# A change to a kernel

A Trainium2 kernel in raw Bass. Each change is traced through the code before it is run; then its result is given, and at the end why.

## The inputs

From the reference program:

~~~python
D_MODEL = 1024
BATCH = 1
SEQ = 512
DEPTH = 2
DEC_BATCH = 8
DEC_SEQ = 1
PAST_LEN = 4096
PAGE_SIZE = 128
N_MIXERS = 2
N_A_LAYERS = (DEPTH + 1) // 2
N_B_LAYERS = DEPTH // 2
D_CONV = D_MODEL
CONV_A_W = 3
D_RNN = D_MODEL
N_RG_BLOCKS = 8
RG_BLOCK = D_RNN // N_RG_BLOCKS
CONV_B_W = 4
RG_C = 8.0
N_GROUPS = 4
EXP_PER_GROUP = 8
N_EXPERTS = N_GROUPS * EXP_PER_GROUP
TOP_K = 2
D_EXPERT = 512
MOE_BLOCK = 128
ALPHA = (2.0 * DEPTH) ** 0.25
BETA = (8.0 * DEPTH) ** -0.25
LN_EPS = 1e-5
kernel_name = "hybrid_shortconv_rglru_hmoe_step"
~~~

The reference program's inputs, by name, type and shape:

~~~text
x_prompt: float32 [1, 512, 1024]
x_sample: float32 [8, 1, 1024]
state_conv_a: float32 [1, 8, 2, 1024]
state_conv_b: float32 [1, 8, 3, 1024]
state_h: float32 [1, 8, 1024]
a_w_in: float32 [1, 1024, 3072]
a_conv_w: float32 [1, 3, 1024]
a_w_out: float32 [1, 1024, 1024]
b_w_in: float32 [1, 1024, 2048]
b_conv_w: float32 [1, 4, 1024]
b_conv_b: float32 [1, 1024]
b_gate_a_w: float32 [1, 8, 128, 128]
b_gate_a_b: float32 [1, 1024]
b_gate_x_w: float32 [1, 8, 128, 128]
b_gate_x_b: float32 [1, 1024]
b_lambda: float32 [1, 1024]
b_w_out: float32 [1, 1024, 1024]
ln1_g: float32 [2, 1024]
ln1_b: float32 [2, 1024]
ln2_g: float32 [2, 1024]
ln2_b: float32 [2, 1024]
moe_w_group: float32 [2, 1024, 4]
moe_w_expert: float32 [2, 1024, 32]
moe_w_gate: float32 [2, 32, 1024, 512]
moe_w_up: float32 [2, 32, 1024, 512]
moe_w_down: float32 [2, 32, 512, 1024]
~~~

## The kernel

This version passes the check below. Parts that the changes do not touch are left out, as marked.

~~~python
from contextlib import ExitStack
import concourse.bass as bass
from concourse import mybir
F32 = mybir.dt.float32
BF16 = mybir.dt.bfloat16
I32 = mybir.dt.int32
ALU = mybir.AluOpType
ACT = mybir.ActivationFunctionType
AX = mybir.AxisListType.X
P = 128
D = 1024
KT = D // P
SEQ = 512
DEC = 8
T = SEQ + DEC
TT = 104
NT = T // TT
# ... lines 18 to 32 left out
ROWS = 64
CAP = ROWS
Q = ROWS // 2
# ... lines 36 to 48 left out
R_H = R_SB + DEC * (WB - 1)
R_WB = R_H + DEC
R_BB = R_WB + WB
R_GA = R_BB + 1
R_GX = R_GA + 1
R_LAM = R_GX + 1
R_G1 = R_LAM + 1
R_B1 = R_G1 + DEPTH
R_G2 = R_B1 + DEPTH
R_B2 = R_G2 + DEPTH
NROW = R_B2 + DEPTH
U_IN = (KT, KT // 2 + 1)
U_OUT = 2
POS_IN = (0, U_IN[0] + U_OUT + 3 * NE)
POS_OUT = (POS_IN[0] + U_IN[0], POS_IN[1] + U_IN[1])
POS_EXP = (POS_OUT[0] + U_OUT, POS_OUT[1] + U_OUT)
OUT_BUFS = 3
IN_BUFS = 2
SUMS, TURN_END, SPREAD = 3, 4, 22
SUM_BANK = (5, 0)
ON_TENSOR = ((0, 1, 1, 1, 1), (0, 1, 2, 2, 2))
TURN_BANKS = ((4, 7), (2, 3))
FIRST_WARM = 2
# ... lines 72 to 77 stand in the diff
CHOSEN = tuple(range(TURN_END + 1, SPREAD + 2, 2))
SPLIT = [p + u for p in POS_EXP for u in range(3)]
UNITS = [(c, j) for c in range(0, KT, 2) for j in (1, 2, 0)][1:]
TURNING = (4, 5, 3)
FIXED = (None, 6, 7, 0, 1, 2)
FREED_BY = (None, 1, 2, 4, 5, 6)
KH = KT // 2
PLAIN = 2
SMALL_LOADS = 4
W3 = KT * 3 * P
def part_bank(u, i):
    return TURNING[-u % 3] if i == 0 else TURNING[(1 - u) % 3] if i == 6 else FIXED[i]
DENSE = U_IN[0] + U_OUT
CYCLE = ((2, 3, 4, 5, 6, 7, 0, 1, 8, 9), (0, 1, 8, 9, 2, 5, 6, 3, 4, 7))
SCRATCH = ((0, 1), (5, 6, 7))
ROOM = ((6, 6, 6, 6, 6, 6, 8, 8, 9, 10), (1, 2, 3, 4, 5, 6, 7, 8, 9, 9))
def ring_slot(pos):
    if pos < DENSE:
        return pos
    l = int(pos >= POS_EXP[1])
    return CYCLE[l][(pos - POS_EXP[l]) % RING]
EARLY = [(q, i) for i in (1, 5) for q in range(KT // 2)]
LATE = [(q, i) for q in range(KT // 2) for i in (6, 7, 4)] + [(q, i) for q in range(KT // 2) for i in (3, 2)]
# ... lines 101 to 121 left out
def gathered(e):
    return 16 * sum(x not in CHOSEN for x in range(e, 0, -IN_BUFS))
def gates_before(l):
    return l * (NE + 2 * KT)
def chosen_before(l, e):
    return l * len(CHOSEN) + sum(x < e for x in CHOSEN)
# ... lines 128 to 134 left out
def build(nc, a, outs):
    y_prompt, y_sample, na_p, na_s, nb_p, nb_s, nh_p, nh_s = outs
    with ExitStack() as ctx:
        def sb(name, shape, dt=F32):
            return ctx.enter_context(nc.sbuf_tensor(name, shape, dt))
        def sem(name):
            return ctx.enter_context(nc.semaphore(name))
# ... lines 142 to 149 left out
        C = sb("C", [P, NT * D + TT])
        feat = sb("feat", [P, KT, NROW])
        wr = sb("wr", [P, KT, NC + 2])
        wsq = sb("wsq", [P, NC + 2])
        gb = sb("gb", [P, 2 * DEPTH, KT])
        ident = sb("ident", [P, P])
# ... lines 156 to 158 left out
        before = sb("before", [TT, TT], BF16)
        ones = sb("ones", [TT, TT], BF16)
        iota = sb("iota", [TT, NBLK], BF16)
        slotno = sb("slotno", [TT, ROWS], BF16)
# ... lines 163 to 175 left out
        stat = sb("stat", [TT, 8, NT])
        ps = ctx.enter_context(nc.psum_tensor("ps", [P, 8, 512], F32))
# ... lines 178 to 185 left out
        xk = [C[:TT, i * D:(i + 1) * D] for i in range(NT)]
        sq, sq_sum = (C[:, T:2 * T], C[:, 4 * T:5 * T]), C[:, 0:T]
        wb = C[:, 2 * T:2 * T + KT * NC].rearrange("p (k c) -> p k c", k=KT)
        csum = C[:, 2 * T + KT * NC:2 * T + (KT + 2) * NC].rearrange("p (a c) -> p a c", a=2)
        lT = C[:NC + 2, 3 * T:4 * T]
        def logit_rows(hf):
            return ps[hf * (P // 2):hf * (P // 2) + NC + 2, 6, :HALF]
# ... lines 193 to 209 left out
        lg = route([TT, NT, NC])
        gl, el = lg[:, :, :GROUPS], lg[:, :, GROUPS:]
# ... lines 212 to 234 left out
        lgm = rowover.rearrange("p a b -> p (a b)")[:, :NT * NC].rearrange("p (i c) -> p i c", i=NT)
# ... lines 236 to 239 left out
        slots0 = rowover[:, :NT, :]
# ... lines 241 to 275 left out
        rows0, rows1 = xg[0][:, :D // 2], xg[1][:, :D // 2]
        xgT = A[:, 3 * D:3 * D + KT * ROWS].rearrange("p (k t) -> p k t", k=KT)
        gated = A[:, 2 * D:2 * D + FH]
        hidT = A[:, 2 * D + FH:2 * D + FH + FT * ROWS]
        yo = [A[:, 3 * D + KT * ROWS:4 * D], Bt[:, 7 * 512:8 * 512], A[:, 2 * D + 512:3 * D]]
# ... lines 281 to 292 left out
        L = range(DEPTH)
        mm_in = [sem(f"mm_in{l}") for l in L]
        mm_gate = sem("mm_gate")
        ev_a = [sem(f"ev_a{l}") for l in L]
        ev_b = [sem(f"ev_b{l}") for l in L]
        h_done = [sem(f"h_done{l}") for l in L]
        xc_done = sem("xc_done")
        lam_ok = sem("lam_ok")
        pad_ok = sem("pad_ok")
        sig_ok = sem("sig_ok")
        act_gate = sem("act_gate")
        gelu_in = sem("gelu_in")
        piece_ok = sem("piece_ok")
        sq_in = sem("sq_in")
        sum_ok = sem("sum_ok")
        st_mm = sem("st_mm")
        st_sb = sem("st_sb")
        out_mm = sem("out_mm")
        bc_mm = sem("bc_mm")
        bc_ok = sem("bc_ok")
        gb_in = sem("gb_in")
        zT_done = sem("zT_done")
        zsq_ok = sem("zsq_ok")
        zsum_ok = sem("zsum_ok")
# ... lines 317 to 322 stand in the diff
        x1_out = sem("x1_out")
        mean_ok = sem("mean_ok")
        dev_ok = sem("dev_ok")
        sq2_ok = sem("sq2_ok")
        turned1 = sem("turned1")
        turned2 = sem("turned2")
        xT_dve = sem("xT_dve")
        xT_act = sem("xT_act")
        final_out = sem("final_out")
        g_mul = sem("g_mul")
        v_mul = [sem(f"v_mul{l}") for l in L]
        var_ok = sem("var_ok")
        rstd_ok = sem("rstd_ok")
        x_done = sem("x_done")
        x_done2 = sem("x_done2")
        scaled = sem("scaled")
        logit_mm = sem("logit_mm")
        gaps_ok = sem("gaps_ok")
        exp_ok = sem("exp_ok")
        pick_ok = sem("pick_ok")
        rank_mm = sem("rank_mm")
        expert0_dve = sem("expert0_dve")
        expert0_mm = sem("expert0_mm")
        rows0_ok = sem("rows0_ok")
# ... lines 347 to 351 left out
        t_mm = [sem(f"t_mm{l}") for l in L]
# ... lines 353 to 394 left out
        def router_weights(engine, l):
            for name, lo, hi in (("moe_w_group", 0, GROUPS), ("moe_w_expert", GROUPS, NC)):
                engine.dma_start(wr[:, :, lo:hi], a[name][l].rearrange("(k p) g -> p k g", k=KT)).then_inc(wr_in, 16)
# ... lines 398 to 402 left out
        def _(sp):
# ... lines 404 to 457 left out
            for l in L:
# ... lines 459 to 473 left out
                for u in range(U_OUT):
# ... lines 475 to 477 left out
                    if l == 0 and u == 1:
                        sp.wait_ge(zero_ok, 1)
                        for i in range(NT + 1):
                            n_ = TT if i < NT else P - TT
                            sp.dma_start(rows_dram[i * TT:i * TT + n_].rearrange("t k (h n) -> t (k h) n", h=2),
                                         zeros[:n_].unsqueeze(1).broadcast_to([n_, 2 * TOPK, 512])).then_inc(zero_out, 16)
# ... lines 484 to 505 left out
            sp.dma_start(y_sample[:, 0, :], xk[NT - 1][LAST:]).then_inc(final_out, 16)
        @block.gpsimd
        def _(pool):
            n = [0]
            def step(ins):
                n[0] += 1
                ins.then_inc(pool_c, 1)
                pool.wait_ge(pool_c, n[0])
            step(pool.memset(ident[:, :], 0.0))
            step(pool.memset(before[:, :], 1.0))
            pool.affine_select(out=ident[:, :], in_=ident[:, :], compare_op=ALU.not_equal, fill=1.0,
# ... lines 517 to 523 left out
            pool.memset(wr[:, :, NC:NC + 1], 1.0).then_inc(consts, 1)
            pool.memset(wr[:, :, NC + 1:], 0.0).then_inc(consts, 1)
            pool.memset(wsq[:, :NC + 1], 0.0).then_inc(consts, 1)
            pool.memset(wsq[:, NC + 1:], 1.0).then_inc(consts, 1)
# ... lines 528 to 544 left out
            for l in L:
                for i in range(1, NT, 2):
                    pool.wait_ge(xn_done, 2 * NT * l + i + 1)
                    pool.dma_start(x1_dram[l][i * TT:(i + 1) * TT, :], xk[i]).then_inc(x1_out, 16)
# ... lines 549 to 552 left out
                def gather(e):
                    if e >= IN_BUFS:
                        pool.wait_ge(t_mm[l], e - IN_BUFS + 2)
# ... lines 556 to 565 left out
                for e in range(END + OUT_BUFS + 1):
                    if 0 < e < NE and e not in CHOSEN:
# ... lines 568 to 577 left out
                with pool.If(n_over > 0):
                    pool.wait_ge(t_mm[l], END + 1)
# ... lines 580 to 599 left out
                def normal(i):
                    pool.wait_ge(norm_ok, n2 + i + 1)
                    pool.tensor_scalar(xk[i], xk[i], stat[:, 3, i:i + 1], stat[:, 4, i:i + 1], ALU.mult, ALU.add
# ... lines 603 to 607 left out
        def _(pe):
# ... lines 609 to 614 left out
            def turn_tile(x, banks):
                xv = x.rearrange("r (k p) -> r k p", k=KT)
                for k in range(KT):
                    mm = pe.transpose(ps[:, banks[k // 4], (k % 4) * TT:(k % 4 + 1) * TT], xv[:, k, :],
                                      ident[:TT, :TT])
                return mm
            def warm(n, bank=3):
                for _ in range(n):
                    pe.matmul(ps[:, bank, :P], ident[:, :], ident[:, :], start=True, stop=True)
# ... lines 624 to 687 left out
            for l in L:
# ... lines 689 to 717 left out
                def state_rows():
                    for c in range(KT):
                        mm = pe.transpose(ps[:n_new, STATE_BANK + c // 4, (c % 4) * P:(c % 4 + 1) * P],
                                          new_cols[:, c, :n_new], ident[:, :])
                    mm.then_inc(st_mm, 1)
                def logits(n, free=0):
# ... lines 724 to 727 left out
                    for hf in range(2):
                        mm = pe.matmul(logit_rows(hf), wr[:, m, :], xT[:, m, hf * HALF:(hf + 1) * HALF],
# ... lines 730 to 732 left out
                def turn_token(i):
                    if i >= 3:
                        pe.wait_ge(xn_done, 2 * NT * l + i - 2)
                    for m in range(KT):
                        mm = pe.transpose(ps[:TT, 2 * (i % 3) + m // 4, (m % 4) * P:(m % 4 + 1) * P],
                                          xT[:, m, i * TT:(i + 1) * TT], ident[:, :])
                    mm.then_inc(turned1, 1)
# ... lines 740 to 789 left out
                    pe.wait_ge(piece_ok, 5 * l + 3 + n)
                    out_product(l, *LATE[n], late_at(n), KH - 1, KH).then_inc(out_mm, 1)
                pe.wait_ge(h_done[l], KT)
                for n in range(3, len(LATE)):
                    q, i = LATE[n]
                    bank_free(late_at(n))
                    late_sum(q, i)
                    free = 0
                    if (q, i) == (1, 3):
                        pe.wait_ge(zT_done, KT * l + KT // 2)
                        free = (2, 1)[l]
                    if (q, i) == (2, 3) or (l, q, i) == (1, 0, 3):
                        free = 1
                    out_product(l, q, i, late_at(n), free=free).then_inc(out_mm, 1)
                    if q and i == 7:
                        logits(q - 1)
                    if i == 2:
                        logits(KT // 2 + q - 1)
                logits(KT - 1, free=1)
                for part in range(2):
                    pe.wait_ge((zsum_ok, zsq_ok)[part], (KT - 1 + part) * (l + 1))
                    for hf in range(2):
                        mm = pe.matmul(logit_rows(hf), wsq[:, :],
# ... lines 813 to 826 stand in the diff
                for j in range(NT - 1):
                    mm = pe.matmul(ps[:TT, 7, 256 + j + 1:256 + NT], ones[:, :],
# ... lines 829 to 841 stand in the diff
                          start=True, stop=False)
                for j in range(NT):
                    mm = pe.matmul(ps[:TT, 7, (j + 1) * NE:(NT + 1) * NE].rearrange("p (i e) -> p i e", e=NE), ones[:, :],
# ... lines 845 to 856 stand in the diff
                            pe.wait_ge(hot_ok, 4 * l + c // NT + 1)
                        for h in range(2):
                            mm = pe.matmul(ps[h * ROWS:h * ROWS + Q, 5, :NE], rowhot[:, c, h * Q:(h + 1) * Q],
                                           ohtok[:, c // NT, c % NT, :], start=(c == 0), stop=(c == TOPK * NT - 1))
                    mm.then_inc(idx_mm, 1)
                def sums(at, n_, hot, width, rhs):
                    for c in range(TOPK * NT):
                        for h in range(2):
                            cols = slice(h * Q, (h + 1) * Q) if width == Q else slice(0, ROWS)
                            mm = pe.matmul(ps[h * ROWS:h * ROWS + width, 5, at:at + n_], hot[:, c, cols], rhs(c),
                                           start=(c == 0), stop=(c == TOPK * NT - 1))
                    return mm
                def destinations():
                    pe.wait_ge(hot_ok, 4 * l + 3)
                    sums(64, NE, rowhot, ROWS, lambda c: ohdest[:, c // NT, c % NT, :]).then_inc(idx_mm, 1)
                def overflow_rows():
                    pe.wait_ge(hot_ok, 4 * l + 4)
                    sums(128, OVER, rowover, Q, lambda c: blkhot[:, c, :])
                    sums(192, OVER, rowover, ROWS, lambda c: blkdest[:, c, :]).then_inc(idx_mm, 1)
                def turn_rows(x, done, free=False, ks=range(KT)):
                    xv = x.rearrange("r (p k) -> r k p", k=KT)
                    for k in ks:
                        mm = pe.transpose(ps[:, k // 4, (k % 4) * P:(k % 4 + 1) * P], xv[:, k, :], ident[:, :])
# ... lines 880 to 883 left out
                def choose_rows(e):
                    pe.wait_ge(expert0_dve, chosen_before(l, e) + 2 * (l + 1) + 1)
                    for i in range(NT):
                        xv = xk[i].rearrange("r (p q h b) -> r h q p b", q=2, h=2, b=2)
                        for h in range(2):
                            mm = pe.matmul(ps[h * ROWS:(h + 1) * ROWS, 7, :], slots1[:, i, :], xv[:, h],
# ... lines 890 to 892 left out
                    mm.then_inc(expert0_mm, 1)
                def turn_chosen(e):
                    pe.wait_ge(rows0_ok, chosen_before(l, e) + 2 * (l + 1) + 1)
                    for q in range(2):
                        rv = rows1[:, q * 256:(q + 1) * 256].rearrange("r (p b) -> r b p", b=2)
                        for b in range(2):
                            mm = pe.transpose(ps[:, q, b * P:(b + 1) * P], rv[:, b, :], ident[:, :])
                    mm.then_inc(t_mm[l], 1)
# ... lines 901 to 906 left out
                def project(u, slot, free, first=False, split=False, halves=False):
                    for k in range(KT):
# ... lines 909 to 916 left out
                        for hf in range(2):
                            col = k * FE + hf * FH
                            mm = pe.matmul(ps[hf * ROWS:(hf + 1) * ROWS, (GATE_BANK, 3)[u], :FH],
# ... lines 920 to 927 left out
                def spread_norm(q, g, b):
                    for n_, (r, h, bank) in enumerate(((g, 0, 5), (g, 1, 7), (b, 0, 5), (b, 1, 7))):
                        if n_ >= 2:
                            pe.wait_ge(bc_ok, 4 * q + n_ - 1)
                        for k in range(4):
                            mm = pe.matmul(ps[:TT, bank, k * P:(k + 1) * P],
                                           feat[:, 4 * h + k, r:r + 1].broadcast_to([P, TT]), ident[:, :],
                                           start=True, stop=True)
                        mm.then_inc(bc_mm, 1)
                def turn_hidden(done, free=False):
                    gv = gated.rearrange("r (p k) -> r k p", k=2)
                    for c in range(2):
                        mm = pe.transpose(ps[:, 4, c * P:(c + 1) * P], gv[:, c, :], ident[:, :])
# ... lines 941 to 943 left out
                def down(slot, done, split=False, halves=False):
                    for m in range(FT):
                        if halves:
                            half_in(last_down, 2, m, FT)
                        at = (m % 2) * P + (m // 2) * ROWS
                        for nh in range(2):
                            mm = pe.matmul(ps[nh * ROWS:(nh + 1) * ROWS, 2, :], hidT[:, at:at + ROWS],
# ... lines 951 to 955 left out
                def expert(e, sums_too=False):
# ... lines 957 to 966 left out
                    def next_rows(free, ks=range(KT)):
                        pe.wait_ge(gath[IN_BUFS * l + b], gathered(e + 1))
                        turn_rows(xg[b], t_mm[l], free, ks)
                    if e + 1 in CHOSEN:
# ... lines 971 to 980 left out
                    if e + 1 in CHOSEN:
# ... lines 982 to 993 left out
                def turn_end():
                    pe.wait_ge(end_ok, l + 1)
                    for i in range(NT):
                        for h in range(2):
                            mm = pe.matmul(ps[h * ROWS:(h + 1) * ROWS, 7 - 2 * (i // 4), (i % 4) * TT:(i % 4 + 1) * TT],
                                           hotend[:, i, :], ident[:TT, :TT], start=True, stop=True)
# ... lines 1000 to 1012 left out
                with pe.If(n_over > 0):
                    pe.wait_ge(y_act[l], END)
                    pe.wait_ge(t_sb[l], NE + 1)
                    pe.matmul(ps[:ROWS, 3, :ROWS], ident[:, :ROWS], ident[:, :ROWS], start=True,
                              stop=True).then_inc(v_y[l], 1)
                    with pe.Fori(0, n_over) as o:
                        pe.wait_ge(v_gath[l], o * 16 + 16)
                        pe.matmul(ps[:ROWS, 3, :ROWS], ident[:, :ROWS], ident[:, :ROWS], start=True, stop=True)
# ... lines 1021 to 1043 left out
                def add_end(i):
                    for nh in range(2):
                        r = slice(nh * ROWS, (nh + 1) * ROWS)
# ... lines 1047 to 1057 left out
                for i in range(NT):
# ... lines 1059 to 1062 left out
                    if l == 0:
# ... lines 1064 to 1070 left out
                        turn_tile(xk[i], TURN_BANKS[i % 2]).then_inc(turned2, 1)
# ... lines 1072 to 1077 left out
        def _(act):
            n = [0]
            def step(ins):
                n[0] += 1
                ins.then_inc(act_c, 1)
                act.wait_ge(act_c, n[0])
# ... lines 1084 to 1092 left out
            for c in range(2):
                act.wait_ge(mm_in[0], c + 1)
                act.activation(halves(tmp[c]), banks(c), ACT.Copy).then_inc(ev_a[0], 1)
            for u in range(len(UNITS)):
# ... lines 1097 to 1099 left out
                act.activation(tmp[5][:, (u % 2) * HALF:(u % 2 + 1) * HALF], ps[:, part_bank(u, 0), :HALF], ACT.Copy
# ... lines 1101 to 1107 left out
            for l in L:
                def early_copies(lo, hi):
                    for n_ in range(lo, hi):
                        act.wait_ge(out_mm, NPART * l + n_ + 1)
                        act.activation(out_copy(l, n_), ps[:, out_bank(l, n_), :HALF], ACT.Copy).then_inc(ev_a[l], 1)
                if l == 0:
                    early_copies(0, len(EARLY))
                if l == 1:
# ... lines 1116 to 1136 left out
                    for c in range(KT):
                        act.wait_ge(mm_in[1], 2 * c + 1)
                        act.wait_ge(xc_done, c) if c >= 1 else act.wait_ge(pad_ok, 2)
                        act.activation(pad[:, WB - 1:].rearrange("p (a b) -> p a b", a=2), banks(0),
                                       ACT.Copy).then_inc(ev_a[1], 1)
# ... lines 1142 to 1144 left out
                        act.activation(halves(tmp[c % 2]), banks(1), ACT.Copy).then_inc(ev_b[1], 1)
# ... lines 1146 to 1151 left out
                def norm_rows(q, scale):
                    for n_, (out, h, bank) in enumerate(((gain, 0, 5), (gain, 1, 7), (shift, 0, 5), (shift, 1, 7))):
                        act.wait_ge(bc_mm, 4 * q + n_ + 1)
                        act.activation(out[:, h * 512:(h + 1) * 512], ps[:TT, bank, :], ACT.Copy,
# ... lines 1156 to 1158 left out
                    if n_ >= 3:
                        act.wait_ge(zsum_ok, (KT - 1) * l + n_ - 1)
                    act.activation(sq[n_ % 2] if n_ else sq_sum, xT[:, COMPLETE[n_], :], ACT.Square).then_inc(zsq_ok, 1)
                n_new = (10, 20)[l]
                if l == 0:
                    act.wait_ge(consts, CONSTS)
                    step(act.activation(act_tmp[:, :], eps[:, :], ACT.Sqrt))
                act.wait_ge(h_done[l], KT)
                square(0)
                for m in range(1, KT):
                    square(m)
                act.wait_ge(lt_mm, l + 1)
                act.activation(lT[:, HALF:], logit_rows(1), ACT.Copy).then_inc(lt_ok, 1)
                def store(i):
                    act.wait_ge(xn_done, 2 * NT * l + i + 1)
                    act.dma_start(x1_dram[l][i * TT:(i + 1) * TT, :], xk[i]).then_inc(row_in, 16)
                act.wait_ge(var_ok, l + 1)
                act.activation(stat[:, 2, :], stat[:, 2, :], ACT.Sqrt).then_inc(rstd_ok, 1)
                act.wait_ge(norm_ok, l + 1 + l * NT)
                for i in range(NT):
                    act.wait_ge(turned1, NT * l + i + 1)
                    act.activation(xk[i].rearrange("r (a b) -> r a b", a=2), ps[:TT, 2 * (i % 3):2 * (i % 3) + 2, :],
                                   ACT.Identity, bias=stat[:, 4, i:i + 1], scale=stat[:, 3, i:i + 1]).then_inc(xn_done, 1)
# ... lines 1182 to 1198 stand in the diff
                step(act.activation(gated[:TT, :1], half_neg[:, :1], ACT.Silu))
                def states():
                    act.wait_ge(st_mm, l + 1)
                    for h in range(2):
                        act.activation(yo[1 + h][:n_new, :], ps[:n_new, STATE_BANK + h, :], ACT.Copy).then_inc(st_sb, 1)
                    act.wait_ge(st_sb, 2 * (l + 1))
                    for h in range(2):
                        rows, cols = yo[1 + h], slice(h * 512, (h + 1) * 512)
                        if l == 0:
                            act.dma_start(na_p[0, 0][:, cols], rows[0:2]).then_inc(state_out, 16)
                            act.dma_start(na_s[0, :, 1, cols], rows[2:10]).then_inc(state_out, 16)
                        else:
                            act.dma_start(nb_p[0, 0][:, cols], rows[0:3]).then_inc(state_out, 16)
                            act.dma_start(nb_s[0, :, 2, cols], rows[3:11]).then_inc(state_out, 16)
                            act.dma_start(nh_p[0][:, cols], rows[11:12]).then_inc(state_out, 16)
                            act.dma_start(nh_s[0][:, cols], rows[12:20]).then_inc(state_out, 16)
                def expert(e):
                    act.wait_ge(mm_gate, gates_before(l) + e + 1)
                    act.wait_ge(h_mm[l], e)
                    act.activation(gated, ps[:, GATE_BANK, :FH], ACT.Silu).then_inc(silu_ok[l], 1)
                    if e == 0:
                        states()
                    if e == END:
                        step(act.activation(act_tmp[:, :], eps[:, :], ACT.Sqrt))
                    if e + 1 in CHOSEN:
# ... lines 1224 to 1230 left out
                    act.activation(yo[j], ps[:, 2, :], ACT.Copy).then_inc(y_act[l], 1)
                def chosen_rows(e):
                    act.wait_ge(expert0_mm, chosen_before(l, e) + 2 * (l + 1) + 1)
                    act.wait_ge(t_mm[l], e)
                    act.activation(rows1, ps[:, 7, :], ACT.Copy).then_inc(rows0_ok, 1)
# ... lines 1236 to 1244 left out
                with act.If(n_over > 0):
                    all_rows_out(act, l)
                    with act.Fori(0, n_over) as o:
# ... lines 1248 to 1250 left out
                        act.activation(yo[0], ps[:, 2, :], ACT.Copy).then_inc(v_ya[l], 1)
# ... lines 1252 to 1254 left out
                def spread(i):
                    act.wait_ge(mean_ok, NT * l + i + 1)
                    act.activation(picks[l][i][:, 0, :], xk[i], ACT.Square, bias=stat[:, 5, i:i + 1], scale=1.0 / 32,
                                   accum_out=stat[:, 6, i:i + 1]).then_inc(sq2_ok, 1)
                    act.wait_ge(sq2_ok, NT * l + i + 1)
                    act.activation(stat[:, 2, i:i + 1], stat[:, 6, i:i + 1], ACT.Sqrt, bias=eps[:, :]
# ... lines 1261 to 1268 left out
                def result(i):
                    rows = prompt_rows(i)
                    act.wait_ge(x_done2, i + 1)
                    act.dma_start(y_prompt[0, i * TT:i * TT + rows, :], xk[i][:rows]).then_inc(final_out, 16)
# ... lines 1273 to 1281 left out
        def _(dve):
            n = [0]
            def step(ins):
                n[0] += 1
                ins.then_inc(dve_c, 1)
                dve.wait_ge(dve_c, n[0])
# ... lines 1288 to 1290 left out
            for nh in range(2):
                dve.memset(dest_base[nh * ROWS:(nh + 1) * ROWS, :], float(NODEST + nh)).then_inc(consts, 1)
            def token_sums():
                for part in range(4):
                    dve.wait_ge(x_in[part], 16)
                for k in range(KH):
                    t1, t2, t3, t4 = (pieces[4 * t + k] for t in range(4))
                    b = [[token_part(a_, hf)[:, k, :] for hf in range(2)] for a_ in range(2)]
                    step(tt(t1, b[0][1], b[0][0], ALU.subtract))
                    step(tt(t2, b[1][1], t1, ALU.subtract))
                    tt(t3, b[1][1], b[0][1], ALU.subtract)
                    ins = tt(t4, b[1][0], t2, ALU.subtract)
                ins.then_inc(setup_dve, 1)
            def weight_sums(u):
# ... lines 1305 to 1312 left out
                step(tt(s3, a11, a21, ALU.subtract))
                step(tt(a21, a21, a22, ALU.add))
                step(tt(s2, a21, a11, ALU.subtract))
                tt(s4, a12, s2, ALU.subtract).then_inc(setup_dve, 1)
# ... lines 1317 to 1336 left out
            def state_taps(l, r_state, r_w, taps):
                out = conv0[:, l, :, :]
                for w in range(taps):
                    st = feat[:, :, r_state + w:r_state + DEC * taps:taps]
                    wv = feat[:, :, r_w + w:r_w + w + 1].broadcast_to([P, KT, DEC])
# ... lines 1342 to 1345 left out
                if l == 1:
                    bv = feat[:, :, R_BB:R_BB + 1].broadcast_to([P, KT, DEC])
# ... lines 1348 to 1385 left out
            def out_pieces(l, c):
# ... lines 1387 to 1390 left out
                if c < KH:
                    ins = tt(t1, high, low, ALU.subtract)
# ... lines 1393 to 1395 left out
                elif c < KT - 1:
                    step(tt(t2, high, t1, ALU.subtract))
                    tt(t3, high, hT[:, k, HALF:], ALU.subtract)
                    ins = tt(t4, low, t2, ALU.subtract)
                    if c == KT - 2:
                        ins.then_inc(piece_ok, 1)
                else:
                    tt(t2, high, t1, ALU.subtract).then_inc(piece_ok, 1)
                    tt(t3, high, hT[:, k, HALF:], ALU.subtract).then_inc(piece_ok, 1)
                    dve.wait_ge(piece_ok, 5 * l + 3)
                    tt(t4, low, t2, ALU.subtract).then_inc(piece_ok, 1)
# ... lines 1407 to 1416 left out
            def out_s2(l, q):
                if l == 0:
                    dve.wait_ge(out_mm, q + 1)
                summed(out_sum(l, q, 0), out_part_w(l, 2 * q + 1, 0), out_part_w(l, 2 * q, 0), ALU.subtract)
            def out_s3(l, q):
                if l == 0:
                    dve.wait_ge(out_mm, KT // 2 + q + 1)
                summed(out_sum(l, q, 1), out_part_w(l, 2 * q + 1, 1), out_sum(l, q, 0), ALU.subtract)
            def out_s4(l, q):
                summed(out_sum(l, q, 0), out_part_w(l, 2 * q, 1), out_sum(l, q, 0), ALU.subtract)
# ... lines 1427 to 1439 left out
            def st(r, i):
                return stat[:, r, i:i + 1]
            for l in L:
# ... lines 1443 to 1489 left out
                        out_pieces(1, c)
                    for c in range(KT):
                        conv(c)
                        if c >= 1:
                            recurrence(c - 1)
                        if 2 <= c < 2 + KT // 2:
                            for add in (out_s1, out_s2, out_s3):
                                add(1, c - 2)
                    recurrence(KT - 1)
                def add_square(m):
                    dve.wait_ge(zsq_ok, KT * l + m + 1)
                    if m:
                        tt(sq_sum, sq_sum, sq[m % 2], ALU.add).then_inc(zsum_ok, 1)
                        dve.wait_ge(zsum_ok, (KT - 1) * l + m + 1)
                    else:
                        dve.memset(stat[:, 7, :], 0.0).then_inc(zsum_ok, 1)
                def router_scale():
                    dve.wait_ge(wr_in, 32 * (l + 1))
                    dve.wait_ge(gb_in, 16 * 2 * DEPTH)
                    tt(wb, wr[:, :, :NC], feat[:, :, R_B1 + l].unsqueeze(2).broadcast_to([P, KT, NC]), ALU.mult)
                    tt(wr[:, :, :NC], wr[:, :, :NC], feat[:, :, R_G1 + l].unsqueeze(2).broadcast_to([P, KT, NC]),
                       ALU.mult).then_inc(wg_ok, 1)
# ... lines 1512 to 1518 stand in the diff
                taken = [EV_B0[l]]
                finished = [KT * l]
                def part(q, i):
                    n_ = LATE.index((q, i))
                    dve.wait_ge(out_mm, NPART * l + len(EARLY) + n_ + 1)
                    return ps[:, out_bank(l, late_at(n_)), :HALF]
                def taken_part(q, i, dst, x):
                    tt(dst, x, part(q, i), ALU.add).then_inc(ev_b[l], 1)
                    taken[0] += 1
                    dve.wait_ge(ev_b[l], taken[0])
                def last_part(q, i, dst):
                    tt(dst, dst, part(q, i), ALU.add).then_inc(zT_done, 1)
                    finished[0] += 1
                    dve.wait_ge(zT_done, finished[0])
                def early_z(q):
                    c = 2 * q
                    dve.wait_ge(ev_a[l], EV_A0[l] + q + 1)
                    stt(z_half(c, 0), z_half(c, 0), ALPHA, out_copy(l, q), ALU.mult, ALU.add)
                    dve.wait_ge(ev_a[l], EV_A0[l] + KT // 2 + q + 1)
                    p5 = out_copy(l, KT // 2 + q)
                    stt(z_half(c + 1, 1), z_half(c + 1, 1), ALPHA, p5, ALU.mult, ALU.add)
                    step(stt(z_half(c, 1), z_half(c, 1), ALPHA, p5, ALU.mult, ALU.add))
# ... lines 1541 to 1551 left out
                        early_z(q)
                    taken_part(q, 6, z_sum, p1)
                    step(tt(z_half(c, 1), z_half(c, 1), z_sum, ALU.add))
                    taken_part(q, 7, z_sum2, z_sum)
                    tt(z_half(c + 1, 1), z_half(c + 1, 1), z_sum2, ALU.add)
                    step(stt(z_half(c + 1, 0), z_half(c + 1, 0), ALPHA, z_sum2, ALU.mult, ALU.add))
                    last_part(q, 4, z_half(c + 1, 0))
                    out_s4(l, q)
                    if q == 0:
                        router_scale()
                    if q:
                        add_square(q - 1)
                for q in range(KT // 2):
                    c = 2 * q
                    taken_part(q, 3, z_half(c, 1), z_half(c, 1))
                    add_square(KT // 2 + q - 1)
                    if q == 1:
                        router_sums()
                    last_part(q, 2, z_half(c, 0))
                dve.wait_ge(lt_mm, l + 1)
                dve.tensor_copy(lT[:, :HALF], logit_rows(0)).then_inc(lt_ok, 1)
                dve.wait_ge(logit_mm, l + 1)
                dve.wait_ge(consts, CONSTS)
# ... lines 1575 to 1590 stand in the diff
                def v5(k):
                    return s5[:, k, :]
                def v10(k):
                    return s10[:, k, :]
                def over(v, n_):
                    return v.unsqueeze(2).broadcast_to([TT, NT, n_])
                def over10(v, n_):
                    return v.unsqueeze(2).broadcast_to([TT, TOPK * NT, n_])
                def ranks(n_):
                    return rev[:, NE - n_:].unsqueeze(1).broadcast_to([TT, NT, n_])
                def by_expert(v):
                    return v.rearrange("p k i e -> p (k i) e")
                step(dve.tensor_reduce(v5(0), gl, AX, ALU.max))
                step(tt(above0, el[:, :, 1:EPG], over(el[:, :, 0], EPG - 1), ALU.is_gt))
                tt(v5(12), gl[:, :, 0], v5(0), ALU.is_equal)
                step(dve.tensor_reduce(v5(11), above0, AX, ALU.add))
                stt(picked0[:, :], v5(11), float(TOPK), v5(12), ALU.is_lt, ALU.mult).then_inc(expert0_dve, 1)
                step(tt(ohg, gl, over(v5(0), GROUPS), ALU.is_equal))
                step(tt(ohg, ohg, ranks(GROUPS), ALU.mult))
                step(dve.tensor_reduce(v5(1), ohg, AX, ALU.max))
                step(tt(ohg, over(v5(1), GROUPS), ranks(GROUPS), ALU.not_equal))
                step(stt(elm.rearrange("p i (g e) -> p i g e", g=GROUPS),
                         ohg.unsqueeze(3).broadcast_to([TT, NT, GROUPS, EPG]), -BIG,
                         el.rearrange("p i (g e) -> p i g e", g=GROUPS), ALU.mult, ALU.add))
                dve.wait_ge(expert0_mm, (2 + len(CHOSEN)) * l + 1)
                step(stt(v5(13), ps[:TT, 7, 256:256 + NT], 1.0, picked0[:, :], ALU.add, ALU.mult))
                stt(slots0, slotno[:, :].unsqueeze(1).broadcast_to([TT, NT, ROWS]), 1.0, over(v5(13), ROWS),
                    ALU.add, ALU.is_equal).then_inc(expert0_dve, 1)
                for k in range(TOPK):
                    step(dve.tensor_reduce(v5(4 + k), elm, AX, ALU.max))
                    step(tt(key, elm, over(v5(4 + k), NE), ALU.is_equal))
                    step(tt(key, key, ranks(NE), ALU.mult))
                    step(dve.tensor_reduce(s10[:, 0, k * NT:(k + 1) * NT], key, AX, ALU.max))
# ... lines 1624 to 1629 left out
                tt(v5(7), v5(5), v5(4), ALU.subtract).then_inc(gaps_ok, 1)
                tt(gsh, gl, over(v5(0), GROUPS), ALU.subtract).then_inc(gaps_ok, 1)
                dve.wait_ge(rank_mm, l + 1)
                ranked = ps[:TT, 7, :NT * NE].unsqueeze(1).broadcast_to([TT, TOPK, NT * NE])
                step(tt(prod, oh.rearrange("p k i e -> p k (i e)"), ranked, ALU.mult))
                dve.wait_ge(t_mm[l], 2)
                for h in range(2):
                    for b in range(2):
                        k, at = 4 + 2 * h + b, b * P + h * ROWS
                        ins = tsc(xgT[:, k, :], ps[:, 1, at:at + ROWS], gb[:, 2 * l, k:k + 1], ALU.mult,
# ... lines 1640 to 1642 left out
                step(dve.tensor_reduce(v10(1), pv, AX, ALU.add))
                for k in range(TOPK):
                    b = slice(k * NT, (k + 1) * NT)
                    tt(rowhot[:, b, :], over(s10[:, 1, b], ROWS), slotno[:, :].unsqueeze(1).broadcast_to([TT, NT, ROWS]),
                       ALU.is_equal).then_inc(hot_ok, 1)
                step(dve.tensor_copy(cnt, ps[:TT, 7, NT * NE:(NT + 1) * NE]))
                step(tt(big8, cnt.unsqueeze(2).broadcast_to([TT, NE, MAXQ]),
                        thr[:, :].unsqueeze(1).broadcast_to([TT, NE, MAXQ]), ALU.is_gt))
                step(dve.tensor_reduce(nbl, big8, AX, ALU.add))
                dve.wait_ge(idx_mm, 3 * l + 1)
                for h in range(2):
                    b = slice(h * ROWS, h * ROWS + Q)
# ... lines 1655 to 1660 left out
                step(dve.tensor_reduce(v5(2), gex, AX, ALU.add))
# ... lines 1662 to 1668 left out
                step(dve.tensor_tensor_scan(cum, wr[:TT, 0, NC:NC + 1].broadcast_to([TT, NE]), nbl, 0.0, ALU.mult, ALU.add))
                step(tt(start, cum, nbl, ALU.subtract))
                step(tt(pv, by_expert(oh), start.unsqueeze(1).broadcast_to([TT, TOPK * NT, NE]), ALU.mult))
                step(dve.tensor_reduce(v10(2), pv, AX, ALU.add))
                step(tt(cmpq, over10(v10(1), MAXQ), thr[:, :].unsqueeze(1).broadcast_to([TT, TOPK * NT, MAXQ]),
                        ALU.is_ge))
                step(dve.tensor_reduce(v10(3), cmpq, AX, ALU.add))
                def overflow():
# ... lines 1677 to 1680 left out
                    step(tt(v10(7), v10(7), v10(5), ALU.subtract))
                    step(tt(v10(7), v10(7), v10(6), ALU.mult))
                    step(tt(v10(7), v10(7), v10(5), ALU.add))
                    step(tt(rowover, over10(v10(4), ROWS), slotno[:, :].unsqueeze(1).broadcast_to([TT, TOPK * NT, ROWS]),
                            ALU.is_equal))
                    step(tt(blkhot, over10(v10(7), OVER),
                            iota[:, NE:NBLK].unsqueeze(1).broadcast_to([TT, TOPK * NT, OVER]), ALU.is_equal))
# ... lines 1688 to 1692 left out
                    step(tt(ovcmp, cum[0:1, :].unsqueeze(1).broadcast_to([1, OVER, NE]),
                            iota[0:1, :OVER].unsqueeze(2).broadcast_to([1, OVER, NE]), ALU.is_le))
                    step(dve.tensor_reduce(s10[0:1, 8:12, :].rearrange("p a b -> p (a b)")[:, :OVER], ovcmp, AX, ALU.add))
                    dve.wait_ge(idx_mm, 3 * l + 2)
                    tsc(dest[:, :NE], ps[:, 5, 64:64 + NE], dest_base[:, 0:1], ALU.add).then_inc(idx_ok[l], 1)
                def overflow_blocks():
                    dve.wait_ge(idx_mm, 3 * l + 3)
                    for h in range(2):
                        b = slice(h * ROWS, h * ROWS + Q)
# ... lines 1702 to 1706 left out
                def turned_rows(done, half, ready, v, n_half):
                    dve.wait_ge(done, v)
                    turned = ps[:, 0:2, :].rearrange("p b (k h u q) -> p (b k) h u q", h=2, u=2, q=Q)
                    tt(xgT.rearrange("p k (h q) -> p k h q", h=2), turned[:, :, :, 0, :],
                       gb[:, 2 * l, :].unsqueeze(2).unsqueeze(3).broadcast_to([P, KT, 2, Q]), ALU.mult).then_inc(half, 1)
                    dve.wait_ge(half, n_half)
                    tt(xgT, xgT, gb[:, 2 * l + 1, :].unsqueeze(2).broadcast_to([P, KT, ROWS]), ALU.add).then_inc(ready, 1)
                def turned_chosen(done, half, ready, v, n_half):
# ... lines 1715 to 1717 left out
                    for q in range(2):
                        ins = tt(out[:, q], ps[:, q, :2 * P].rearrange("p (b h t) -> p b h t", b=2, h=2),
                                 g[:, q].unsqueeze(3).broadcast_to([P, 2, 2, ROWS]), ALU.mult)
                    ins.then_inc(half, 1)
                    dve.wait_ge(half, n_half)
                    tt(xgT, xgT, gb[:, 2 * l + 1, :].unsqueeze(2).broadcast_to([P, KT, ROWS]), ALU.add).then_inc(ready, 1)
# ... lines 1724 to 1727 left out
                def slots(e):
                    if e > CHOSEN[0]:
                        dve.wait_ge(expert0_mm, chosen_before(l, e) + 2 * (l + 1))
                    stt(slots1, slotno[:, :].unsqueeze(1).broadcast_to([TT, NT, ROWS]), 1.0, over(place[:, :, e], ROWS),
# ... lines 1732 to 1734 left out
                def turned_hidden(ready):
                    dve.tensor_copy(hidT, ps[:, 4, :FT * ROWS]).then_inc(ready, 1)
                def expert(e, more=True):
# ... lines 1738 to 1743 left out
                    if more:
                        (turned_chosen if e + 1 in CHOSEN else turned_rows)(t_mm[l], g_mul, t_sb[l], e + 3, END * l + e + 1)
                def residual(i):
                    step(tt(xk[i], xk[i], gain, ALU.mult))
                    return tt(xk[i], xk[i], shift, ALU.add)
                def end_rows():
                    step(tt(rowhot, rowhot, over10(v10(11), ROWS), ALU.mult))
                    step(tsc(v10(5), v10(6), -1.0, ALU.mult, 1.0, ALU.add))
                    step(tt(v10(4), v10(11), v10(5), ALU.mult))
                    step(tt(wts[:, :], wts[:, :], v10(4), ALU.subtract))
                    tt(hotend, rowhot[:, :NT, :], rowhot[:, NT:, :], ALU.add).then_inc(end_ok, 1)
                def weight_idents():
                    tt(scaled_ident, ident[:TT, :TT].unsqueeze(1).broadcast_to([TT, 9, TT]),
                       wts[:, :9].unsqueeze(2).broadcast_to([TT, 9, TT]), ALU.mult)
                    tt(last_ident, ident[:TT, :TT], wts[:, 9:10].broadcast_to([TT, TT]), ALU.mult).then_inc(diag_ok, 1)
# ... lines 1759 to 1762 left out
                for e in range(END):
                    expert(e)
                    if e == CHOSEN[0] - 2:
                        places()
                    if e + 2 in CHOSEN:
# ... lines 1768 to 1785 left out
                with dve.If(n_over > 0):
# ... lines 1787 to 1795 left out
                    dve.memset(stat[:, 7, :], 0.0).then_inc(over_done[l], 1)
# ... lines 1797 to 1799 left out
                def last_expert(i):
                    dve.wait_ge(last_mm, NT * l + i + 1)
                    z = xk[i].rearrange("r (a b) -> r a b", a=2)
# ... lines 1803 to 1816 left out
                def deviation(i):
# ... lines 1818 to 1820 left out
                    stt(picks[l][i][:, 1, :], xk[i], st(1, i), gain, ALU.add, ALU.mult).then_inc(dev_ok, 1)
                def affine(i):
# ... lines 1823 to 1825 left out
                    stt(xk[i], picks[l][i][:, 1, :], st(3, i), shift, ALU.mult, ALU.add).then_inc(x_done2, 1)
                def chosen(i, k):
                    dve.wait_ge(rows_in_sb[i], 16 * (l + 1))
                    step(stt(xk[i], picks[l][i][:, k, :], wts[:, k * NT + i:k * NT + i + 1], xk[i], ALU.mult, ALU.add))
# ... lines 1830 to 1876 left out
~~~

## The check

Each version is built for the chip and then run in the instruction-level simulator with its race detector on. The run must end, and the outputs must be finite and agree with the reference within bounds. A version can fail by a data race, a semaphore race, a deadlock, NaN or inf, wrong values, a read of memory that it has not written, or a refusal by the build. The simulator fills memory that was never written with NaN and refuses most reads of bytes that still belong to an earlier tile. The race detector takes semaphore waits and drains, with what follows from them, as order. Queue order serves between TensorE's matmuls and transposes, except in the row-tile case below; on another engine it does not order a compute instruction's write after an earlier compute instruction's read, whatever the distance. It also counts as data races, when nothing orders them, two engines on one PSUM bank and 32-partition quadrant, reads included; two matmuls from different row tiles of one tiling mode into one bank and quadrant; and two Pool instructions in which different Q7 cores both read or both write the same 16 partitions, the cores being counted from each operand's start partition. A wait on an engine's compute instruction covers its earlier compute instructions. Most reads of SBUF or PSUM bytes last written under another tensor's name are refused, padding included.

## Change 1, to the kernel above

~~~diff
--- before.py
+++ after.py
@@ -72,6 +72,7 @@
 ROW_IN = 1
 WARM = 12
 GATE_BANK = 6
+FIRST_BANKS = (6, 4)
 NC = GROUPS + NE
 END = NE - 1
 LAST_NORM = SPREAD + NT + 2
@@ -317,6 +318,8 @@
         wg_ok = sem("wg_ok")
         lt_mm = sem("lt_mm")
         lt_ok = sem("lt_ok")
+        csum_ok = sem("csum_ok")
+        half_mm = sem("half_mm")
         t_dve = sem("t_dve")
         norm_ok = sem("norm_ok")
         xn_done = sem("xn_done")
@@ -813,14 +816,15 @@
                                        (sq_sum, sq[(KT - 1) % 2])[part][:, hf * HALF:(hf + 1) * HALF],
                                        start=False, stop=(part == 1))
                 mm.then_inc(lt_mm, 1)
-                turn_token(0)
+                pe.wait_ge(csum_ok, l + 1)
+                pe.matmul(ps[:TT, 7, :2 * NC], wr[:, 0, NC:NC + 1].broadcast_to([P, TT]),
+                          csum[:, :, :].rearrange("p a c -> p (a c)"), start=True, stop=True)
                 pe.wait_ge(lt_ok, 2 * (l + 1))
                 for i in range(NT):
-                    pe.transpose(ps[:TT, 6, i * (NC + 2):(i + 1) * (NC + 2)], lT[:, i * TT:(i + 1) * TT],
-                                 ident[:NC + 2, :NC + 2])
-                pe.matmul(ps[:TT, 6, 200:200 + 2 * NC], wr[:, 0, NC:NC + 1].broadcast_to([P, TT]),
-                          csum[:, :, :].rearrange("p a c -> p (a c)"), start=True, stop=True).then_inc(logit_mm, 1)
-                for i in range(1, NT - 1):
+                    mm = pe.transpose(ps[:TT, 6, i * (NC + 2):(i + 1) * (NC + 2)], lT[:, i * TT:(i + 1) * TT],
+                                      ident[:NC + 2, :NC + 2])
+                mm.then_inc(logit_mm, 1)
+                for i in range(NT - 1):
                     turn_token(i)
                 pe.wait_ge(expert0_dve, (2 + len(CHOSEN)) * l + 1)
                 pe.matmul(ps[:TT, 7, 256:256 + NT], before[:, :], picked0[:, :], start=True, stop=False)
@@ -829,13 +833,27 @@
                                    picked0[:, j:j + 1].broadcast_to([TT, NT - 1 - j]), start=False, stop=(j == NT - 2))
                 mm.then_inc(expert0_mm, 1)
                 turn_token(NT - 1)
+                def pick_first(q, i):
+                    xv = xk[i].rearrange("r (p q h b) -> r h q p b", q=2, h=2, b=2)
+                    for h in range(2):
+                        mm = pe.matmul(ps[h * ROWS:(h + 1) * ROWS, FIRST_BANKS[q], :256], slots0[:, i, :],
+                                       xv[:, h, q], start=(i == 0), stop=(i == NT - 1))
+                    return mm
+                def turn_first(q):
+                    pe.wait_ge(rows0_ok, (2 + len(CHOSEN)) * l + q + 1)
+                    rv = rows0[:, q * 256:(q + 1) * 256].rearrange("r (p b) -> r b p", b=2)
+                    for b in range(2):
+                        mm = pe.transpose(ps[:, q, b * P:(b + 1) * P], rv[:, b, :], ident[:, :])
+                    mm.then_inc(t_mm[l], 1)
                 pe.wait_ge(expert0_dve, (2 + len(CHOSEN)) * l + 2)
                 for i in range(NT):
                     pe.wait_ge(xn_done, 2 * NT * l + i + 1)
-                    xv = xk[i].rearrange("r (p q h b) -> r h q p b", q=2, h=2, b=2)
-                    for h in range(2):
-                        mm = pe.matmul(ps[h * ROWS:(h + 1) * ROWS, 6, :], slots0[:, i, :], xv[:, h],
-                                       start=(i == 0), stop=(i == NT - 1))
+                    mm = pick_first(0, i)
+                mm.then_inc(half_mm, 1)
+                for i in range(NT):
+                    mm = pick_first(1, i)
+                    if i == 1:
+                        turn_first(0)
                 mm.then_inc(expert0_mm, 1)
                 pe.wait_ge(pick_ok, l + 1)
                 pe.matmul(ps[:TT, 7, :(NT + 1) * NE], before[:, :], picked.rearrange("p i e -> p (i e)"),
@@ -845,12 +863,7 @@
                                    picked[:, j, :].unsqueeze(1).broadcast_to([TT, NT - j, NE]),
                                    start=False, stop=(j == NT - 1))
                 mm.then_inc(rank_mm, 1)
-                for q in range(2):
-                    pe.wait_ge(rows0_ok, (2 + len(CHOSEN)) * l + q + 1)
-                    rv = rows0[:, q * 256:(q + 1) * 256].rearrange("r (p b) -> r b p", b=2)
-                    for b in range(2):
-                        mm = pe.transpose(ps[:, q, b * P:(b + 1) * P], rv[:, b, :], ident[:, :])
-                    mm.then_inc(t_mm[l], 1)
+                turn_first(1)
                 def row_numbers():
                     for c in range(TOPK * NT):
                         if c % NT == 0:
@@ -1182,17 +1195,22 @@
                     if i % 2 == 1:
                         store(i - 1)
                 store(NT - 1)
-                act.wait_ge(expert0_mm, (2 + len(CHOSEN)) * l + 2)
-                for q in range(2):
-                    act.activation(rows0[:, q * 256:(q + 1) * 256], ps[:, 6, q * 256:(q + 1) * 256], ACT.Copy
+                def first_rows(q):
+                    act.activation(rows0[:, q * 256:(q + 1) * 256], ps[:, FIRST_BANKS[q], :256], ACT.Copy
                                    ).then_inc(rows0_ok, 1)
-                act.wait_ge(t_mm[l], 1)
-                for h in range(2):
+                def first_scaled(h):
                     for b in range(2):
                         k, at = 2 * h + b, b * P + h * ROWS
                         ins = act.activation(xgT[:, k, :], ps[:, 0, at:at + ROWS], ACT.Identity,
                                              bias=gb[:, 2 * l + 1, k:k + 1], scale=gb[:, 2 * l, k:k + 1])
                     ins.then_inc(t_sb[l], 1)
+                act.wait_ge(half_mm, l + 1)
+                first_rows(0)
+                act.wait_ge(t_mm[l], 1)
+                first_scaled(0)
+                act.wait_ge(expert0_mm, (2 + len(CHOSEN)) * l + 2)
+                first_rows(1)
+                first_scaled(1)
                 act.wait_ge(gaps_ok, 2 * l + 2)
                 act.activation(gex, gsh, ACT.Exp).then_inc(exp_ok, 1)
                 act.activation(s5[:, 8, :], s5[:, 7, :], ACT.Exp).then_inc(exp_ok, 1)
@@ -1512,7 +1530,7 @@
                 def router_sums():
                     dve.wait_ge(wg_ok, l + 1)
                     dve.tensor_reduce(csum[:, 0, :], wr[:, :, :NC].rearrange("p k c -> p c k"), AX, ALU.add)
-                    step(dve.tensor_reduce(csum[:, 1, :], wb.rearrange("p k c -> p c k"), AX, ALU.add))
+                    dve.tensor_reduce(csum[:, 1, :], wb.rearrange("p k c -> p c k"), AX, ALU.add).then_inc(csum_ok, 1)
                 def z_half(m, hf):
                     return xT[:, m, hf * HALF:(hf + 1) * HALF]
                 z_sum, z_sum2 = out_copy(l, len(EARLY)), out_copy(l, len(EARLY) + 1)
@@ -1575,16 +1593,16 @@
                 def by_token(v):
                     return v.unsqueeze(2).broadcast_to([TT, NT, NC])
                 def by_logit(c):
-                    return ps[:TT, 6, 200 + c * NC:200 + (c + 1) * NC].unsqueeze(1).broadcast_to([TT, NT, NC])
+                    return ps[:TT, 7, c * NC:(c + 1) * NC].unsqueeze(1).broadcast_to([TT, NT, NC])
                 raw = ps[:TT, 6, :NT * (NC + 2)].rearrange("p (i c) -> p i c", i=NT)
                 step(tsc(stat[:, 0, :], raw[:, :, NC], 1.0 / D, ALU.mult))
                 step(tt(stat[:, 1, :], stat[:, 0, :], stat[:, 0, :], ALU.mult))
                 step(stt(stat[:, 2, :], raw[:, :, NC + 1], 1.0 / D, stat[:, 1, :], ALU.mult, ALU.subtract))
                 tsc(stat[:, 2, :], stat[:, 2, :], 0.0, ALU.max, LN_EPS, ALU.add).then_inc(var_ok, 1)
-                step(tt(lgm, by_token(stat[:, 0, :]), by_logit(0), ALU.mult))
-                step(tt(lg, raw[:, :, :NC], lgm, ALU.subtract))
+                tt(lgm, by_token(stat[:, 0, :]), by_logit(0), ALU.mult)
                 dve.wait_ge(rstd_ok, l + 1 + l * NT)
                 step(dve.reciprocal(stat[:, 3, :], stat[:, 2, :]))
+                step(tt(lg, raw[:, :, :NC], lgm, ALU.subtract))
                 stt(stat[:, 4, :], stat[:, 0, :], -1.0, stat[:, 3, :], ALU.mult, ALU.mult).then_inc(norm_ok, 1)
                 step(tt(lg, lg, by_token(stat[:, 3, :]), ALU.mult))
                 step(tt(lg, lg, by_logit(1), ALU.add))
~~~

### Trace

1. The hunks in order.
 - Constants: `FIRST_BANKS = (6, 4)`.
 - Semaphores: `csum_ok` and `half_mm` are added.
 - PE: the `csum` matmul moves from bank 6, columns 200.., to bank 7, columns 0..71. It now runs before the `lT` transposes and behind `csum_ok`. `logit_mm` goes on the last transpose, and `turn_token(0)` moves behind it.
 - PE: the first expert's pick is split into two 256-column halves, in banks 6 and 4. `half_mm` follows the first. `turn_first(0)` sits inside the second, and `turn_first(1)` comes after `rank_mm`.
 - ACT: `first_rows` and `first_scaled` are interleaved (`rows0`, `xgT`, `t_sb`).
 - DVE: `router_sums` increments `csum_ok` instead of stepping. `by_logit` reads bank 7. The `lgm` product loses its step and `lg` moves behind the reciprocal.

2. `csum` data. `csum_ok` rises once per layer, on the second `tensor_reduce`, and PE waits for `l + 1`. The first reduce is earlier on the same engine, so the wait covers it. With NC = 36, `csum` occupies C columns 1328..1399. The squares are at 520..1039 and 2080..2599, the running sum at 0..519 and `lT` at 1560..2079, so the concurrent `lT` copies do not touch it. `xk[1]` (1024..2047) does overlap it. Its ACT write waits for `norm_ok`, which follows DVE's wait on `logit_mm`. Matmuls complete in program order according to the Trainium skill (TensorE page), so `logit_mm` on the last transpose covers the earlier `csum` matmul. Both values 1 and 2 match their layers.

3. Is bank 7 free at the new matmul? DVE reads late parts from banks chosen by the unprinted `out_bank`. `csum_ok` alone would be too early to cover every part read, as it comes at q = 1. Before it, PE also waits for `zsum_ok` 7(l+1): `add_square` m = 0..6, the last of them after `taken_part(3, 3, ...)`. One part read remains, `last_part(3, 2, ...)`. PE waits for `zsq_ok` 8(l+1), which is `square(7)`, the square of the last completed column. Its gating line is left out. `logits(KT - 1)` also reads that column, and its result has to be final. The value-bearing chain therefore puts all part reads first. The early ACT copies are consumed by DVE before this point.

4. Bank 7 afterwards. DVE reads `by_logit(0)` and `by_logit(1)` after its `logit_mm` wait. PE next writes bank 7 at column 256, behind `expert0_dve` at (2+|CHOSEN|)l + 1, which is posted by the `picked0` instruction after both reads. Between them come `turn_token(0..3)`, in banks 0/1, 2/3, 4/5 and 0/1. No conflict. The later `start=True` clears bits only, and nobody needs the old 72 columns by then.

5. Removed steps on DVE. After `router_sums`, `last_part(1, 2, ...)` increments `zT_done` and waits for it, which covers the reduces for later writers. `lgm` is written unstepped. The next own wait is the step on `reciprocal(stat[:, 3, :], ...)`, which covers the earlier `lgm` instruction, and only then does `lg = raw - lgm` read it. `stat[:, 4]` reads `stat[:, 3]` after the same step. The lgm product has one PSUM input and the `lg` subtraction has one (`raw`), so the one-PSUM-input rule holds. `step` counts with `n[0]`, so fewer steps shift no literal in the printed code.

6. `turn_token` order. It is now 0,1,2,3 after `logit_mm`. Trip 3 waits for `xn_done` 10l+1, which needs `norm_ok`, which needs from PE nothing later than `logit_mm`, already posted. Trip 4 waits for 10l+2 and uses banks 2/3. No cycle.

7. Pick, half 0. `xv[:, h, q]` has shape [104, 128, 2], 256 elements, against output [64, 256]. Column p*2+b in half q is what the old column q*256+p*2+b held. Trips i = 0..4 have start at 0 and stop at 4. h = 0 writes partitions 0..63 and h = 1 writes 64..127, which are different quadrants, so the interleaved groups do not clear each other. K = 104 is one row tile. Bank 6 was last read by DVE (`raw`) before `expert0_dve` value +2, for which PE waits.

8. Pick, half 1, in bank 4. Its previous content is `turn_token(2)`, read by ACT for `xn_done` 10l+3. The first pick loop ends having waited for 10l+5, so the bank is free. Could `state_rows` be pending there, given that `STATE_BANK` is not printed? Token turns overwrite banks 0..5 and the transposes and the ones matmul overwrite 6 and 7, while ACT reads state rows only in `expert(0)`. So any state rows written earlier would be lost. They must come after the printed block, and by then bank 4 has been read.

9. `turn_first(0)` after pick trip i = 1. It waits for `rows0_ok` +1. ACT posts that after `half_mm` l+1, which PE posted before the second loop. There is no cycle. It writes bank 0, last holding `turn_token(3)`, which ACT read for 10l+4. Bank 4's accumulation is untouched because a `start` clears only its own bank. The function's `mm` is local, so `expert0_mm` lands on `pick_first(1, 4)`.

10. ACT. `first_rows(0)` reads bank 6 while PE writes banks 4 and 0. Then `t_mm` ≥ 1 gates `first_scaled(0)`, reading bank 0 columns 0..63 and 128..191 while PE writes bank 4 or 7. `expert0_mm` +2 gates `first_rows(1)` on bank 4. `first_scaled(1)` reads bank 0 at 64..127 and 192..255. PE's `turn_first(1)` writes bank 1, not 0. The `t_sb` increments remain two in number, in the order h = 0, 1. Bank 0's next turn waits for later conditions whose counts are unchanged. Banks 6 and 4 are reused by the gate and `turn_hidden` only after `turn_first(1)` has waited for `rows0_ok` +2.

11. `t_mm` ≥ 1 now comes inside the second half of the pick and before `rank_mm`. Who relied on it? The printed gather waits for e, with e ≥ 2, so at least 2. DVE waits for 2. ACT's `xgT` write (A columns 3072..3583) is earlier than before. Pick half 1 reads `xk` in C and `slots0` inside `rowover`, whose storage is unprinted. Overflow rewrites `rowover` while expert rows live in `xgT`, so the two cannot share bytes. Routing temporaries that DVE writes before `pick_ok` could alias `xgT` only through unprinted lines, and nothing printed shows it. `rows0` was already written concurrently with those temporaries.

12. Remaining waits. ACT waits for `gaps_ok` after `first_scaled(1)`. DVE posts it before its `t_mm` wait for 2. PE's rank work needs `pick_ok`, which in the printed order needs nothing new from ACT. No cycle. Two extra semaphores join the list.

13. Weighing. Every changed access that can be traced closes. The riskiest new access is `pick_first(1, i)` in bank 4, closed by `pe.wait_ge(xn_done, 2 * NT * l + i + 1)` at i = 4 before it and `rows0_ok` +2 after it. Next is the earlier `xgT` write, whose only exposure is unprinted aliasing. The forecast is a pass, with a small remainder for a data race.

Verdict before the run: it passes the check (chance of passing: 88 in 100).

### Result

The version passed the check. It also gave the right result on a Trainium2 chip.

## Why change 1 passed

A near version failed with a data race:

~~~text
PsumBankConflict: PSUM bank conflict (core 0): Activation READ(ps) and the earlier PE WRITE(ps) both use PSUM bank 6, partitions 0-31, and nothing orders them: the earlier instruction is PE instruction #538 and engine Activation is only synchronized with PE instructions through #535.
Prior Instruction I-1941 :  PE Matmult out=[dt.float32@ps_set+3328:[[4096, 64], [1, 256]]] in=[dt.float32@C_set+1028:[[5224, 104], [8, 128], [1, 2]], dt.float32@Bt_set+2212:[[4160, 104], [1, 64]]] start_tensor_calc=False stop_tensor_calc=False tile_size=(128, 64) tile_position=(0, 0) 
[cut]
~~~

From that version to this one:

~~~diff
--- before.py
+++ after.py
@@ -73,4 +73,5 @@
 WARM = 12
 GATE_BANK = 6
+FIRST_BANKS = (6, 4)
 NC = GROUPS + NE
 END = NE - 1
@@ -836,5 +837,5 @@
                     xv = xk[i].rearrange("r (p q h b) -> r h q p b", q=2, h=2, b=2)
                     for h in range(2):
-                        mm = pe.matmul(ps[h * ROWS:(h + 1) * ROWS, 6, q * 256:(q + 1) * 256], slots0[:, i, :],
+                        mm = pe.matmul(ps[h * ROWS:(h + 1) * ROWS, FIRST_BANKS[q], :256], slots0[:, i, :],
                                        xv[:, h, q], start=(i == 0), stop=(i == NT - 1))
                     return mm
@@ -1196,5 +1197,5 @@
                 store(NT - 1)
                 def first_rows(q):
-                    act.activation(rows0[:, q * 256:(q + 1) * 256], ps[:, 6, q * 256:(q + 1) * 256], ACT.Copy
+                    act.activation(rows0[:, q * 256:(q + 1) * 256], ps[:, FIRST_BANKS[q], :256], ACT.Copy
                                    ).then_inc(rows0_ok, 1)
                 def first_scaled(h):
~~~

The most fragile point is the overlap of the two halves of the pick. After `act.wait_ge(half_mm, l + 1)`, ACT reads the first half with `first_rows(0)` while PE already runs `pick_first(1, i)`. Nothing orders that read against the trips i = 0 and i = 1. The later trips follow `turn_first(0)`, whose wait for `rows0_ok` puts them after it. `FIRST_BANKS = (6, 4)` keeps them legal: the read is in bank 6, the writes in bank 4.

The near version put both halves in bank 6, with half 1 at `q * 256:(q + 1) * 256`. Its message shows an output at 3328 = 6*512 + 256, 64 partitions from 0, and an input at C 1028 = 1024 + 4. That is `pick_first(1, 1)` with h = 0. ACT was synchronised only through PE #535, and the write is #538. The message does not print the ACT instruction; it is likely `first_rows(0)`. Columns 0..255 and 256..511 are disjoint, but the rule, in the check's text and the Trainium skill's PSUM page, goes by bank and 32-partition quadrant, reads included.

Bank 4 is free because it last held `turn_token(2)`, and the first pick loop waits for `xn_done` up to 10l+5, past the read that posts 10l+3. ACT reads bank 4 only after `expert0_mm`, and `turn_first(0)` inside the second half writes bank 0.

The trace in hindsight. The forecast was right. Step 10 decided it with "reads bank 6 while PE writes banks 4 and 0"; steps 8 and 9 free banks 4 and 0. Step 13 ranks the bank 4 access first and does not name the ACT read beside it, though step 10 had closed that. One detail of step 10 is false: PE does not write bank 0 during `first_rows(0)`, since `turn_first(0)` waits for the `rows0_ok` that this read posts, as step 9 says. The conclusion does not change. Step 3 rested on the unprinted `out_bank` and gating line, step 8 on an inference about `STATE_BANK`, and step 11 on unprinted aliasing. The pass shows no race or wrong value from these in the simulated run. The message also puts the `slots0` operand in `Bt_set`, while `xgT` lies in `A`, which supports part of step 11.

To carry over. When one PSUM result is split so that another engine reads the first part while PE still produces the second, check that the parts lie in different banks (or quadrants), since disjoint columns of one bank do not help. Then check that the last reader of the newly used bank has been waited for.
